# A change to a kernel

A Trainium2 kernel in Tile. Each change is traced through the code before it is run; then its result is given, and at the end why.

## The inputs

From the reference program:

~~~python
D_MODEL = 2048
BATCH = 1
SEQ = 512
DEPTH = 1
GRID_W = 64
MIX_DIM = D_MODEL
CONV_DIM = MIX_DIM // 2
NA_HEADS = 16
NA_HEAD_DIM = 64
NA_DIM = NA_HEADS * NA_HEAD_DIM
CONV_K = 31
WIN_H = 8
WIN_W = 16
IN_COLS = 2 * CONV_DIM + 3 * NA_DIM
D_FF = 5632
FFN_K = 3
EPS = 1e-6
kernel_name = "hybrid_conformer_conv_natten_convffn"
_drawn_inputs = setup_inputs
def setup_inputs(seed: int = 0) -> dict:
    key = jax.random.key(seed)
    ks = jax.random.split(key, 18)
    L = DEPTH
    def nrm(k, shape, scale):
        return jax.random.normal(k, shape, jnp.float32) * scale
    return {
        "x": nrm(ks[0], (BATCH, SEQ, D_MODEL), 1.0),
        "attn_norm_g": 1.0 + nrm(ks[1], (L, D_MODEL), 0.02),
        "w_in": nrm(ks[2], (L, D_MODEL, IN_COLS), D_MODEL ** -0.5),
        "conv_dw_w": nrm(ks[3], (L, CONV_K, CONV_DIM), CONV_K ** -0.5),
        "conv_dw_b": nrm(ks[4], (L, CONV_DIM), 0.02),
        "conv_ln_g": 1.0 + nrm(ks[5], (L, CONV_DIM), 0.02),
        "conv_ln_b": nrm(ks[6], (L, CONV_DIM), 0.02),
        "rpb": nrm(ks[7], (L, NA_HEADS, 2 * WIN_H - 1, 2 * WIN_W - 1), 0.1),
        "conv_out_g": 1.0 + nrm(ks[8], (L, CONV_DIM), 0.02),
        "na_out_g": 1.0 + nrm(ks[9], (L, NA_DIM), 0.02),
        "w_out": nrm(ks[10], (L, MIX_DIM, D_MODEL), MIX_DIM ** -0.5),
        "ffn_norm_g": 1.0 + nrm(ks[11], (L, D_MODEL), 0.02),
        "w_up": nrm(ks[12], (L, D_MODEL, 2 * D_FF), D_MODEL ** -0.5),
        "ffn_dw_w": nrm(ks[13], (L, FFN_K, 2 * D_FF), FFN_K ** -0.5),
        "ffn_dw_b": nrm(ks[14], (L, 2 * D_FF), 0.02),
        "w_down": nrm(ks[15], (L, D_FF, D_MODEL), D_FF ** -0.5),
        "final_norm_g": 1.0 + nrm(ks[16], (D_MODEL,), 0.02),
    }
def setup_inputs(seed=0):
    import zlib
    import numpy as np
    out = dict(_drawn_inputs(seed))
    spreads = {}
    factors = {'conv_dw_b': 2.711,
     'conv_ln_g': 4.234,
     'conv_ln_b': 4.912,
     'conv_out_g': 5.575,
     'na_out_g': 5.259,
     'ffn_norm_g': 5.03,
     'ffn_dw_b': 5.051,
     'final_norm_g': 2.902}
    for name, (base, spread) in spreads.items():
        noise = np.random.default_rng([zlib.crc32(name.encode()), seed]).standard_normal(out[name].shape)
        drawn = base * np.exp(spread * noise) if base else spread * noise
        out[name] = __import__('jax').numpy.asarray(drawn.astype(out[name].dtype))
    for name, factor in factors.items():
        out[name] = (out[name] * factor).astype(out[name].dtype)
    return out
~~~

## The kernel

This version passes the check below.

~~~python
from contextlib import ExitStack, contextmanager
import numpy as np
import concourse.bass as bass
import concourse.tile as tile
from concourse import mybir
from concourse.masks import make_identity
from concourse._compat import with_exitstack
F32 = mybir.dt.float32
F32R = mybir.dt.float32r
AF = mybir.ActivationFunctionType
ALU = mybir.AluOpType
AX = mybir.AxisListType
P = 128
D = 2048
S = 512
GW = 64
CONV = 1024
HEADS = 16
DH = 64
NA = 1024
CK = 31
WH = 8
WW = 16
FF = 5632
EPS = 1e-6
KD = D // P
NC_ = CONV // P
NP_ = HEADS // 2
NF = FF // P
U = 8
PAD = CK // 2
KW = 32
BLK = 16
NB = GW // BLK
KC0 = [0, 8, 24, 32]
H = S // 2
CH = 4
NCH = NF // CH
NT = 79
NR = 7
AHEAD = 3
STAT_AT = 1
TICK = 8
IDLE = 9
NW = 4
NEG = -1.0e30
ORDER = "avaaqaaqavqaaqqqqq"
NORM_AT = 3
RA_AFTER = 6
PCOLS = [("g1", KD), ("dww", NC_ * CK), ("dwb", NC_), ("lng", NC_), ("lnb", NC_), ("cog", NC_),
         ("nag", NC_), ("g2", KD), ("fww", 2 * NF * 3), ("fwb", 2 * NF), ("g3", KD)]
POFF = {}
_o = 0
for _n, _w in PCOLS:
    POFF[_n] = _o
    _o += _w
NPAR = _o
@with_exitstack
def layer(ctx: ExitStack, tc: tile.TileContext, xT, w_in, w_v, w_out, w_up, w_down, par, tab, out):
    nc = tc.nc
    consts = ctx.enter_context(tc.tile_pool(name="consts", bufs=1))
    wpool = ctx.enter_context(tc.tile_pool(name="w", bufs=3))
    tp = ctx.enter_context(tc.tile_pool(name="t", bufs=NT))
    sm = ctx.enter_context(tc.tile_pool(name="sm", bufs=2))
    dram = ctx.enter_context(tc.tile_pool(name="dram", bufs=1, space=bass.MemoryType.DRAM))
    psm = ctx.enter_context(tc.tile_pool(name="psm", bufs=3, space=bass.MemoryType.PSUM))
    psa = ctx.enter_context(tc.tile_pool(name="psa", bufs=1, space=bass.MemoryType.PSUM))
    @contextmanager
    def shifted(by):
        at = tc.cur_priority
        tc.cur_priority = max(at + by, 0)
        yield
        tc.cur_priority = at + (tc.cur_priority - max(at + by, 0))
    def t2(name, dt=F32):
        return tp.tile([P, S], dt, tag="t2k", name=name)
    def t4(shape, name):
        return wpool.tile(shape, F32, tag="raw", name=name, bufs=NR)
    pin = tc.keep_in_program_order
    g1 = consts.tile([P, KD], F32, name="g1")
    pin(nc.scalar.dma_start(g1, par[:, POFF["g1"]:POFF["g1"] + KD]))
    prm = consts.tile([P, NPAR], F32, name="prm")
    def pc(name, i):
        o = POFF[name] + i
        return prm[:, o:o + 1]
    ones = consts.tile([P, P], F32, name="ones")
    nc.vector.memset(ones, 1.0)
    ident = consts.tile([P, P], F32, name="ident")
    make_identity(nc, ident)
    def raw_unit(src, n):
        raw = t4([P, U * P], "raw")
        return raw, nc.sync.dma_start(raw[:, :n], src)
    def parts(raw, n):
        hi = wpool.tile([P, U * P], F32R, tag="whi", name="whi", bufs=NW)
        lo = wpool.tile([P, U * P], F32R, tag="wlo", name="wlo", bufs=NW)
        i = nc.scalar.activation(hi[:, :n], raw[:, :n], AF.Copy)
        j = nc.vector.tensor_sub(lo[:, :n], raw[:, :n], hi[:, :n].bitcast(F32))
        return hi, lo, i, j
    def unit(src, n):
        return parts(raw_unit(src, n)[0], n)[:2]
    def mm3(ps, w, wk, mh, ml, start, stop):
        hi, lo = w[:2]
        a = slice(wk * P, (wk + 1) * P)
        nc.tensor.matmul(ps, hi[:, a], mh, start=start, stop=False)
        nc.tensor.matmul(ps, hi[:, a], ml, start=False, stop=False)
        return nc.tensor.matmul(ps, lo[:, a], mh, start=False, stop=stop)
    steps, asteps = [], []
    def tick(behind):
        for todo in (steps, asteps):
            while todo:
                try:
                    with tc.issue_after(behind.ins):
                        next(todo[0])
                    break
                except StopIteration:
                    todo.pop(0)
    plan, made = [], []
    def weights():
        at = weights.at
        weights.at += 1
        while len(made) < min(at + 1 + AHEAD, len(plan)):
            made.append(plan[len(made)]())
        return made[at]
    weights.at = 0
    def split(src, g, name):
        h, l = t2(name + "h", F32R), t2(name + "l", F32R)
        nc.scalar.activation(h, src, AF.Copy, scale=g)
        nc.vector.scalar_tensor_tensor(l, src, g, h.bitcast(F32), op0=ALU.mult, op1=ALU.subtract)
        return h, l
    def sum_sq(acc, src, first, to=slice(0, S)):
        if first:
            nc.scalar.activation(acc, src, AF.Square)
        else:
            q = t2("sq")[:, to]
            nc.scalar.activation(q, src, AF.Square)
            nc.vector.tensor_add(acc, acc, q)
    def rsqrt_steps(accs, n, name, to=slice(0, S), keep=True, col=None):
        if not isinstance(accs, tuple):
            accs = accs,
        m = (to.stop - to.start) // P
        bank = lambda: (psa.tile([P, 2, S], F32, tag="sc", name="st")[:, 0] if col is None else
                        psa.tile([P, S], F32, tag="po", name="st"))
        ps = bank()
        for i in range(m):
            for acc in accs:
                nc.tensor.matmul(ps[:, i:i + 1], acc[:, to.start + i * P:to.start + (i + 1) * P], ones[:, 0:1],
                                 start=acc is accs[0], stop=acc is accs[-1])
        v, r, y = (sm.tile([P, S // P], F32, tag="rs" + c, name="rs" + c)[:, :m] for c in "vry")
        nc.vector.tensor_scalar(v, ps[:, :m], 1.0 / n, EPS, op0=ALU.mult, op1=ALU.add)
        nc.scalar.activation(r, v, AF.Sqrt)
        nc.vector.reciprocal(r, r)
        nc.vector.scalar_tensor_tensor(y, r, -0.5, r, op0=ALU.mult, op1=ALU.mult)
        nc.vector.tensor_mul(y, y, v)
        nc.vector.scalar_tensor_tensor(y, y, 1.5, r, op0=ALU.add, op1=ALU.mult)
        if col is not None:
            nc.vector.tensor_copy(col, y)
        dg = t2("dg")
        for i in range(m):
            nc.vector.tensor_scalar(dg[:, i * P:(i + 1) * P], ident, y[:, i:i + 1], None, op0=ALU.mult)
        yield
        ps = bank()
        nc.tensor.matmul(ps[:, :m * P], ones, dg[:, :m * P], start=True, stop=True)
        if not keep:
            return ps[:, :m * P]
        res = t2(name)
        nc.scalar.activation(res[:, to], ps[:, :m * P], AF.Copy)
        return res
    def rsqrt_value(g):
        while True:
            try:
                next(g)
            except StopIteration as e:
                return e.value
    xs, x1 = [], []
    acc1 = t2("acc1")
    early = [[], []]
    def piece(u, j, c0, c1):
        if c0 == 0:
            early[j].append((t4([P, U * P], "raw"), wpool.tile([P, U * P], F32R, tag="whi", name="whi", bufs=NW),
                             wpool.tile([P, U * P], F32R, tag="wlo", name="wlo", bufs=NW)))
        n = (NC_, 0)[j]
        raw, hi, lo = (t[:, c0 * P:c1 * P] for t in early[j][u])
        pin(nc.sync.dma_start(raw, w_in[n, :, (u * U + c0) * P:(u * U + c1) * P]))
        pin(nc.scalar.activation(hi, raw, AF.Copy))
        pin(nc.vector.tensor_sub(lo, raw, hi.bitcast(F32)))
    idle = consts.tile([P, 1], F32, name="idle")
    pin(nc.scalar.activation(idle, ones[:, 0:1], AF.Square))
    ps = psa.tile([P, S], F32, tag="po", name="idle")
    for _ in range(IDLE):
        pin(nc.tensor.matmul(ps[:, :P], ones, ones, start=True, stop=True))
    pieces = {k: [(u, j, c0, c1) for j in range(2)]
              for k, u, c0, c1 in ((0, 0, 0, 2), (2, 0, 2, 4), (4, 0, 4, 8), (6, 1, 0, 4), (9, 1, 4, 8))}
    for k in range(KD):
        x1.append(t2("x"))
        last = pin(nc.sync.dma_start(x1[k], xT[k]))
        h, l = t2("xh", F32R), t2("xl", F32R)
        pin(nc.scalar.activation(h, x1[k], AF.Copy, scale=g1[:, k:k + 1]))
        pin(nc.vector.scalar_tensor_tensor(l, x1[k], g1[:, k:k + 1], h.bitcast(F32), op0=ALU.mult, op1=ALU.subtract))
        xs.append((h, l))
        for c in pieces.get(k, ()):
            piece(*c)
    with tc.issue_after(last.ins):
        nc.sync.dma_start(prm, par)
    a_, q_ = iter(range(NC_)), iter(range(NP_))
    v_ = iter(range(2))
    for step in ORDER:
        if step == "v":
            i = next(v_)
            for u in range(KD // 2):
                plan.append(lambda i=i, u=u: unit(w_v[i, u], U * P))
            continue
        i = next(a_ if step == "a" else q_)
        for n in ((NC_ + i, i) if step == "a" else (2 * NC_ + j * NP_ + i for j in range(2))):
            for u in range(KD // U):
                plan.append(lambda n=n, u=u: unit(w_in[n, :, u * U * P:(u + 1) * U * P], U * P))
    del plan[:4]
    for half in range(2):
        for d in range(KD):
            plan.append(lambda half=half, d=d: unit(w_out[half, d], U * P))
    rstd, late = [], []
    rcol = consts.tile([P, S // P], F32, name="rcol")
    def stats1():
        for k in range(KD):
            sum_sq(acc1, x1[k], k == 0)
            if k % 4 == 3:
                yield
        for _ in range(STAT_AT):
            yield
        rstd.append((yield from rsqrt_steps(acc1, D, "rstd1", col=rcol)))
    steps.append(stats1())
    def project(n):
        ps = psm.tile([P, S], F32, tag="mm", name="pj")
        for u in range(KD // U):
            w = weights()
            for k in range(U):
                kk = u * U + k
                m = mm3(ps, w, k, xs[kk][0], xs[kk][1], kk == 0, kk == KD - 1)
                if k % TICK == TICK - 1:
                    tick(m)
            while late and rstd:
                late.pop(0)()
        return ps
    vts = []
    def project_values():
        h = len(vts)
        if h == 0:
            both = psa.tile([P, 2, S], F32, tag="sc", name="pv")
            ps = [both[:, 0], both[:, 1]] + [psm.tile([P, S], F32, tag="mm", name="pv") for _ in range(2)]
        else:
            while late:
                late.pop(0)()
            ps = ([psa.tile([P, S], F32, tag="tr", name="pv", bufs=2)] +
                  [psm.tile([P, S], F32, tag="mm", name="pv") for _ in range(3)])
        for u in range(KD // 2):
            w = weights()
            for c in range(2):
                kk = 2 * u + c
                a = slice(c * S, (c + 1) * S)
                for i in range(S // P):
                    xh, xl = (x[:, i * P:(i + 1) * P] for x in xs[kk])
                    nc.tensor.matmul(ps[i], xh, w[0][:, a], start=kk == 0, stop=False)
                    nc.tensor.matmul(ps[i], xh, w[1][:, a], start=False, stop=False)
                    m = nc.tensor.matmul(ps[i], xl, w[0][:, a], start=False, stop=kk == KD - 1)
                if h == 0:
                    tick(m)
            while late and rstd:
                late.pop(0)()
        vd = dram.tile([S, S], F32, name=f"vd{h}")
        for i in range(S // P):
            t = t2("v")
            nc.scalar.activation(t, ps[i], AF.Copy, scale=rcol[:, i:i + 1])
            nc.sync.dma_start(vd[i * P:(i + 1) * P], t)
        by = vd.rearrange("(r c) d -> r c d", c=GW)
        vt = []
        for b in range(NB):
            for ch in range(2):
                vt.append(t2("vt"))
                for r in range(4):
                    nc.sync.dma_start(vt[-1][r * KW:(r + 1) * KW], by[4 * ch + r, KC0[b]:KC0[b] + KW])
        vts.append(vt)
    def project_first():
        while len(made) < AHEAD:
            made.append(plan[len(made)]())
        both = [psa.tile([P, S], F32, tag="tr", name="pj", bufs=2) for _ in range(2)]
        for kk in range(KD):
            for j in range(2):
                m = mm3(both[j], early[j][kk // U][1:], kk % U, xs[kk][0], xs[kk][1], kk == 0, kk == KD - 1)
            if kk % 4 == 3:
                tick(m)
        return both
    ys, ypair = [], []
    def glu(i):
        pg, pv = project_first() if i == 0 else (project(NC_ + i), project(i))
        late.append(lambda: gated(i, pg, pv))
    def gated(i, pg, pv):
        g = t2("gate")
        nc.vector.tensor_mul(g, pg, rstd[0])
        nc.scalar.activation(g, g, AF.Sigmoid)
        nc.vector.tensor_mul(g, g, rstd[0])
        h = t2("ch")
        nc.vector.tensor_mul(h, pv, g)
        with shifted(600):
            if i % 2 == 0:
                ypair.append(t4([P, 2, S], "y"))
            y = ypair[-1][:, i % 2]
            o = POFF["dww"] + i * CK
            nc.vector.tensor_scalar(y, h, prm[:, o + PAD:o + PAD + 1], pc("dwb", i), op0=ALU.mult, op1=ALU.add)
            for j in range(CK):
                if j != PAD:
                    a, b = max(PAD - j, 0), S + min(PAD - j, 0)
                    nc.vector.scalar_tensor_tensor(y[:, a:b], h[:, a + j - PAD:b + j - PAD], prm[:, o + j:o + j + 1],
                                                   y[:, a:b], op0=ALU.mult, op1=ALU.add)
            ys.append(y)
    ma, ra = [], []
    def group_a():
        yield
        yield
        acc = t2("acc")
        nc.vector.tensor_add(acc, ys[0], ys[1])
        for i in range(2, NC_):
            nc.vector.tensor_add(acc, acc, ys[i])
        yield
        ps = psa.tile([P, 2, S], F32, tag="sc", name="st")[:, 0]
        nc.tensor.matmul(ps, ones, acc, start=True, stop=True)
        mu = t2("mu")
        nc.vector.tensor_scalar(mu, ps, 1.0 / CONV, None, op0=ALU.mult)
        acc = t2("acc")
        for i in range(NC_):
            nc.vector.tensor_sub(ys[i], ys[i], mu)
            sum_sq(acc, ys[i], i == 0)
        yield
        yield
        r = yield from rsqrt_steps(acc, CONV, "rln")
        acc = t2("acc")
        for i in range(NC_):
            nc.vector.tensor_mul(ys[i], ys[i], r)
            nc.scalar.activation(ys[i], ys[i], AF.Silu, scale=pc("lng", i), bias=pc("lnb", i))
            ma.append(split(ys[i], pc("cog", i), "ma"))
        for i in range(NC_):
            sum_sq(acc, ys[i], i == 0)
        for _ in range(RA_AFTER):
            yield
        ra.append((yield from rsqrt_steps(acc, CONV, "ra")))
    aos = []
    acc_na = t2("accna")
    def grid(t, c0, w):
        return t.rearrange("p (r c) -> p r c", c=GW)[:, :, c0:c0 + w]
    def qkv(p):
        got = []
        for j, nm in enumerate("qk"):
            ps = project(2 * NC_ + j * NP_ + p)
            if nm == "q":
                t = t2(nm)
                by = "p (r b c) -> p r b c"
                nc.vector.tensor_mul(t.rearrange("p (b r c) -> p r b c", b=NB, r=WH),
                                     ps.rearrange(by, b=NB, r=WH), rstd[0].rearrange(by, b=NB, r=WH))
            else:
                t = t2(nm)
                nc.vector.tensor_mul(t, ps, rstd[0])
            got.append(t)
        return got
    def attend(p, q, k):
        hps = [slice(j * DH, (j + 1) * DH) for j in range(2)]
        vt = vts[p * 2 // NP_]
        cols = [slice(p % (NP_ // 2) * P + j * DH, p % (NP_ // 2) * P + (j + 1) * DH) for j in range(2)]
        po = psa.tile([P, S], F32, tag="po", name="po")
        soft = []
        def scores(b0):
            both = psa.tile([P, 2, 2, 2 * P], F32, tag="sc", name="sc")
            for i in range(2):
                b = b0 + i
                for j, hp in enumerate(hps):
                    m = nc.tensor.matmul(both[:, j, i, :], q[hp, b * P:(b + 1) * P], grid(k, KC0[b], KW)[hp],
                                         start=True, stop=True)
                    if i or j:
                        pin(m)
            for j in range(2):
                tb = t2("tab").rearrange("p (i k) -> p i k", i=2)
                i = nc.sync.dma_start(tb, tab[2 * p + j][:, b0 // 2:b0 // 2 + 2])
                if p == 0:
                    pin(i)
                s = t2("s").rearrange("p (i k) -> p i k", i=2)
                nc.vector.scalar_tensor_tensor(s, both[:, j], DH ** -0.5, tb, op0=ALU.mult, op1=ALU.add)
                nm = sm.tile([P, 2], F32, tag="nm", name="nm")
                nc.vector.tensor_reduce(nm, s, axis=AX.X, op=ALU.max, negate=True)
                su = sm.tile([P, 2], F32, tag="su", name="su")
                for i in range(2):
                    nc.scalar.activation(s[:, i], s[:, i], AF.Exp, bias=nm[:, i:i + 1], accum_out=su[:, i:i + 1])
                nc.vector.reciprocal(su, su)
                for i in range(2):
                    nc.scalar.activation(s[:, i], s[:, i], AF.Copy, scale=su[:, i:i + 1])
                soft.append(s)
        pts = []
        def turn():
            pts.clear()
            for j in range(2):
                s = soft.pop(0)
                ps = psa.tile([P, 4, P], F32, tag="tr", name="trp", bufs=2)
                for i in range(2):
                    for ch in range(2):
                        m = nc.tensor.transpose(ps[:, 2 * i + ch, :], s[:, i, ch * P:(ch + 1) * P], ident)
                        if i or j or ch:
                            pin(m)
                pt = t2("pt").rearrange("p (c k) -> p c k", c=4)
                nc.scalar.activation(pt, ps, AF.Copy)
                pts.append(pt)
        def values(b0):
            for i in range(2):
                b = b0 + i
                for ch in range(2):
                    for j in (1, 0):
                        hp = hps[j]
                        m = nc.tensor.matmul(grid(po, b * BLK, BLK)[hp], vt[2 * b + ch][:, cols[j]],
                                             pts[j][:, 2 * i + ch, :], start=(ch == 0), stop=(ch == 1))
                        if (i, ch, j) != (0, 0, 1):
                            pin(m)
        scores(0)
        yield
        yield
        turn()
        scores(2)
        yield
        values(0)
        yield
        turn()
        yield
        values(2)
        ao = t2("ao")
        nc.scalar.activation(ao, po, AF.Copy)
        aos.append(ao)
        sum_sq(acc_na, ao, p == 0)
    p, n = -1, 0
    for step in ORDER:
        if step == "v":
            project_values()
            continue
        if step == "a":
            if n < 2:
                with tc.issue_after(last.ins):
                    glu(n)
            else:
                glu(n)
            n += 1
            continue
        p += 1
        steps.append(attend(p, *qkv(p)))
        if p == NORM_AT:
            asteps.append(group_a())
    x2 = []
    for d in range(KD):
        xk = t2("x2")
        nc.sync.dma_start(xk, xT[d])
        x2.append(xk)
    def out_half(m, read):
        for d in range(KD):
            w = weights()
            ps = psm.tile([P, S], F32, tag="mm", name="po2")
            for k in range(U):
                i = mm3(ps, w, k, m[k][0], m[k][1], k == 0, k == U - 1)
            tick(i)
            read(d, ps)
    mb, wait = [], []
    def norm_b():
        r = yield from rsqrt_steps(acc_na, NA, "rna")
        for i in range(NP_):
            nc.vector.tensor_mul(aos[i], aos[i], r)
            mb.append(split(aos[i], pc("nag", i), "mb"))
            if i % 2:
                yield
    def read_a(d, ps):
        wait.append((d, ps))
        while ra and wait:
            d, ps = wait.pop(0)
            t = t2("oa")
            nc.vector.tensor_mul(t, ps, ra[0])
            nc.vector.tensor_add(x2[d], x2[d], t)
    steps.append(norm_b())
    assert len(ma) == NC_
    out_half(ma, read_a)
    assert not steps and not asteps and not wait
    sq2 = [dram.tile([P, S], F32, name=f"sq2{i}") for i in range(2)]
    xd = [dram.tile([P, S], F32, name=f"x2d{d}") for d in range(KD)]
    comb = [[] for _ in range(7)]
    def halves(src, c):
        t = t2("xc", F32R)
        nc.scalar.activation(t[:, :H], src, AF.Copy)
        nc.vector.tensor_sub(t[:, H:], src, t[:, :H].bitcast(F32))
        comb[c].append(t)
    def after(d, ps):
        nc.vector.tensor_add(x2[d], x2[d], ps)
        nc.sync.dma_start(xd[d], x2[d])
        q = t2("sq")
        nc.scalar.activation(q, x2[d], AF.Square)
        if d < 2:
            nc.gpsimd.dma_start(sq2[d], q)
        else:
            nc.gpsimd.dma_start(sq2[d % 2], q, accum_op=ALU.add)
        if d % 2 == 0:
            return
        b = []
        for i in (d - 1, d):
            t = t2("b")
            nc.scalar.activation(t, x2[i], AF.Copy, scale=pc("g2", i))
            b += [t[:, :H], t[:, H:]]
        b11, b12, b21, b22 = b
        t = t2("t")
        t1, t2_ = t[:, :H], t[:, H:]
        nc.vector.tensor_sub(t1, b11, b12)
        nc.vector.scalar_tensor_tensor(t2_, b22, -1.0, t1, op0=ALU.mult, op1=ALU.subtract)
        t = t2("t")
        t3, t4_ = t[:, :H], t[:, H:]
        nc.vector.tensor_sub(t3, b22, b12)
        nc.vector.scalar_tensor_tensor(t4_, t2_, -1.0, b21, op0=ALU.mult, op1=ALU.subtract)
        for c, f in enumerate((t4_, t1, t3, b11, t2_, b21, b22)):
            halves(f, c)
    rstd2 = []
    fwn = consts.tile([P, 3 * NF], F32, name="fwn")
    with tc.issue_after(last.ins):
        nc.vector.tensor_scalar(fwn, prm[:, POFF["fww"] + 3 * NF:POFF["fww"] + 6 * NF], -1.0, None, op0=ALU.mult)
    def stats2():
        acc2, q = t2("acc2"), t2("sq")
        nc.sync.dma_start(acc2, sq2[0])
        nc.sync.dma_start(q, sq2[1])
        yield
        nc.vector.tensor_add(acc2, acc2, q)
        rstd2.append((yield from rsqrt_steps(acc2, D, "rstd2")))
    def factors(f):
        def load(q):
            a[q] = raw_unit(w_up[f, q], U * P)[0]
            return a[q]
        def make(c):
            if c == 0:
                return load(A22)
            if c == 1:
                a["s"] = t4([P, U * P], "ws")
                add(a["s"], load(A21), a[A22])
            elif c == 2:
                add(a[A21], a[A21], load(A11))
                return a[A21]
            elif c == 3:
                return a[A11]
            elif c == 4:
                add(a["s"], a["s"], a[A11])
            elif c == 5:
                return load(A12)
            else:
                add(a["s"], a["s"], a[A12])
            return a["s"]
        a = {}
        return [lambda c=c: parts(make(c), U * P)[:2] for c in range(7)]
    A11, A21, A22, A12 = range(4)
    add = nc.vector.tensor_add
    def down_units(c, i, at):
        n = U // CH
        if not c:
            return ()
        if c < NCH - 1:
            return {3: (4 * i,), 6: (4 * i + n,)}.get(at, ())
        return {(1, 3): (0,), (1, 6): (2,), (2, 3): (4,), (2, 6): (6,), (3, 6): range(8, KD, n)}.get((i, at), ())
    def down_weights(f0, d0):
        return w_down[:, (f0 * KD + d0 * CH) * P:(f0 * KD + d0 * CH + U) * P]
    for c in range(NCH):
        for i in range(CH):
            for at, make in enumerate(factors(c * CH + i)):
                plan.append(make)
                for d0 in down_units(c, i, at):
                    plan.append(lambda c=c, d0=d0: unit(down_weights((c - 1) * CH, d0), U * P))
    out_half(mb, after)
    steps.append(stats2())
    def up(f, between):
        def product(c):
            w = weights()
            ps = (psa.tile([P, S], F32, tag="po", name="pu") if c == 6 else
                  psm.tile([P, S], F32, tag="mm", name="pu"))
            for k in range(U):
                hi, lo = (w[i][:, k * P:(k + 1) * P] for i in range(2))
                m = comb[c][k]
                wide = lambda: nc.tensor.matmul(ps, hi, m, start=k == 0, stop=k == U - 1)
                low = lambda: nc.tensor.matmul(ps[:, H:], lo, m[:, :H], start=False, stop=False)
                if k < U - 1:
                    wide()
                    i = low()
                else:
                    low()
                    i = wide()
            tick(i)
            between(c)
            return ps[:, :H], ps[:, H:]
        def copy(to, ps):
            nc.scalar.activation(to, ps, AF.Copy)
        def pair(name):
            return t2(name).rearrange("p (i t) -> p i t", i=2)
        def both(x):
            return x.unsqueeze(1).broadcast_to([P, 2, H])
        vv, low = pair("vv"), pair("pl")
        for i in range(2):
            m, l = product(i)
            copy(vv[:, i], m)
            copy(low[:, i], l)
        m7, l = product(2)
        add(vv, vv, low)
        low = pair("pl")
        copy(low[:, 0], l)
        m1, l = product(3)
        copy(low[:, 1], l)
        uu, v = pair("uu"), pair("vl")
        u, u2 = uu[:, 0], uu[:, 1]
        add(u2, m7, low[:, 0])
        add(v, vv, both(u2))
        m6, l = product(4)
        add(u, m1, low[:, 1])
        low = pair("pl")
        copy(low[:, 0], l)
        add(u2, u, m6)
        m2, l = product(5)
        add(u2, u2, low[:, 0])
        add(v, v, both(u2))
        add(vv[:, 1], vv[:, 1], u2)
        low, g = pair("pl"), pair("g")
        copy(low[:, 0], l)
        add(g[:, 0], u, m2)
        m3, l = product(6)
        copy(low[:, 1], l)
        add(g[:, 1], vv[:, 1], m3)
        add(g, g, low)
        g, v = (t.rearrange("p i t -> p (i t)") for t in (g, v))
        return g, v
    def up_apart(f, between):
        def product(c):
            w = weights()
            ps = (psa.tile([P, S], F32, tag="po", name="pu") if c == 6 else
                  psm.tile([P, S], F32, tag="mm", name="pu"))[:, :H]
            for k in range(U):
                m = comb[c][k]
                i = mm3(ps, w, k, m[:, :H], m[:, H:], k == 0, k == U - 1)
            tick(i)
            between(c)
            return ps
        vv, v, uu, g = (t2(n).rearrange("p (i t) -> p i t", i=2) for n in ("vv", "vl", "uu", "g"))
        both = lambda x: x.unsqueeze(1).broadcast_to([P, 2, H])
        for i in range(2):
            nc.scalar.activation(vv[:, i], product(i), AF.Copy)
        u, u2 = uu[:, 0], uu[:, 1]
        add(v, vv, both(product(2)))
        nc.scalar.activation(u, product(3), AF.Copy)
        add(u2, u, product(4))
        add(v, v, both(u2))
        add(vv[:, 1], vv[:, 1], u2)
        add(g[:, 0], u, product(5))
        add(g[:, 1], vv[:, 1], product(6))
        return tuple(t.rearrange("p i t -> p (i t)") for t in (g, v))
    def conv3(a, n):
        y = t2("uy")
        o = POFF["fww"] + 3 * n
        w, o = (prm, o) if n < NF else (fwn, o - POFF["fww"] - 3 * NF)
        nc.scalar.activation(y, a, AF.Identity, scale=w[:, o + 1:o + 2], bias=pc("fwb", n))
        nc.vector.scalar_tensor_tensor(y[:, 1:], a[:, :S - 1], w[:, o:o + 1], y[:, 1:], op0=ALU.mult, op1=ALU.add)
        nc.vector.scalar_tensor_tensor(y[:, :S - 1], a[:, 1:], w[:, o + 2:o + 3], y[:, :S - 1],
                                       op0=ALU.mult, op1=ALU.add)
        return y
    def hidden(f, between):
        g, v = (up_apart if f < CH else up)(f, between)
        nc.vector.tensor_mul(g, g, rstd2[0])
        nc.vector.tensor_mul(v, v, rstd2[0])
        g, v = conv3(g, f), conv3(v, NF + f)
        nc.scalar.activation(g, g, AF.Silu)
        nc.vector.tensor_mul(g, g, v)
        return g
    def in_two(g):
        h, l = t2("hh", F32R), t2("hl", F32R)
        nc.scalar.activation(h, g, AF.Copy)
        nc.vector.tensor_sub(l, g, h.bitcast(F32))
        return h, l
    def down(hs, ds, wide=False):
        for d0 in ds:
            w = weights()
            for d in range(d0, d0 + U // CH):
                ps = (psm.tile([P, S], F32, tag="mm", name="pd") if wide and d % 5 > 1 else
                      psa.tile([P, S], F32, tag="tr", name="pd", bufs=2))
                for k in range(CH):
                    mm3(ps, w, (d - d0) * CH + k, *hs[k], k == 0, k == CH - 1)
                t = t2("pdc")
                nc.scalar.activation(t, ps, AF.Copy)
                nc.gpsimd.dma_start(xd[d], t, accum_op=ALU.add)
    pend = None
    for c in range(NCH):
        hs = []
        for i in range(CH):
            last = c == NCH - 1 and i == CH - 1
            hs.append(hidden(c * CH + i, lambda at: None if last else down(pend, down_units(c, i, at))))
        hs = [in_two(h) for h in hs]
        if not last:
            pend = hs
    n = CH
    x2, ws = [], []
    def reload(d):
        x2.append(t2("x2"))
        nc.sync.dma_start(x2[d], xd[d])
    def last_weights(d0):
        raw, _ = raw_unit(down_weights(NF - CH, d0), U * P)
        for i in range(2):
            h, l = t2("dh", F32R), t2("dl", F32R)
            o = slice(i * n * P, (i + 1) * n * P)
            nc.scalar.activation(h, raw[:, o], AF.Copy)
            nc.vector.tensor_sub(l, raw[:, o], h.bitcast(F32))
            ws.append((h, l))
    for d in range(KD // 2):
        reload(d)
    for d in down_units(NCH - 1, CH - 1, 6):
        down(pend, (d,), wide=True)
        last_weights(len(ws))
        last_weights(len(ws))
    for d in range(KD // 2, KD):
        reload(d)
    def finish(d, r, to, apart=False):
        o = t2("fin").rearrange("p (i t) -> p i t", i=2)
        for i in range(2):
            x, g = x2[d + i][:, to], pc("g3", d + i)
            if apart:
                nc.scalar.activation(x, x, AF.Copy, scale=g)
                nc.gpsimd.tensor_mul(o[:, i], x, r)
            else:
                nc.vector.scalar_tensor_tensor(o[:, i], x, g, r, op0=ALU.mult, op1=ALU.mult)
        nc.sync.dma_start(out[d:d + 2, :, to].rearrange("d p t -> p d t"), o)
    def half(to, between):
        acc = t2("acc3")
        for d in range(KD):
            ps = psm.tile([P, S], F32, tag="mm", name="pd")[:, to]
            for k in range(n):
                mm3(ps, ws[d], k, hs[k][0][:, to], hs[k][1][:, to], k == 0, k == n - 1)
            nc.vector.tensor_add(x2[d][:, to], x2[d][:, to], ps)
            if d < KD - 1:
                sum_sq(acc[:, to], x2[d][:, to], d == 0, to=to)
            else:
                q = t2("sq")
                nc.scalar.activation(q[:, to], x2[d][:, to], AF.Square)
            between(d)
        return rsqrt_steps((acc, q), D, "rstd3", to=to, keep=False)
    h0, h1 = slice(0, H), slice(H, S)
    stats, todo = half(h0, lambda d: None), list(range(0, KD, 2))
    r0 = []
    def first_half(d):
        if d == 0:
            next(stats)
        elif d == 2:
            try:
                next(stats)
            except StopIteration as e:
                r0.append(e.value)
        elif d > 2 and d % 5 != 4 and todo:
            finish(todo.pop(0), r0[0], h0)
    r = rsqrt_value(half(h1, first_half))
    assert not todo
    rb = t2("rb")[:, h1]
    nc.scalar.activation(rb, r, AF.Copy)
    for d in range(0, KD, 2):
        apart = d in (2, 8)
        finish(d, rb if apart else r, h1, apart)
def _cols(a):
    return np.asarray(a).reshape(-1, P).T
def _units(w):
    k, n = w.shape
    return w.reshape(k // P, P, n // P, P).transpose(2, 1, 0, 3).reshape(n // P, P, k)
def kernel(**inputs):
    import concourse.bacc as bacc
    from concourse.bass_utils import run_bass_kernel_spmd
    a = {n: np.asarray(v) for n, v in inputs.items()}
    xT = np.ascontiguousarray(a["x"][0].T).reshape(KD, P, S)
    w_in = np.ascontiguousarray(_units(a["w_in"][0][:, :2 * CONV + 2 * NA]))
    wv = a["w_in"][0][:, 2 * CONV + 2 * NA:].reshape(KD // 2, 2, P, 2, S)
    w_v = np.ascontiguousarray(wv.transpose(3, 0, 2, 1, 4).reshape(2, KD // 2, P, 2 * S))
    wo = a["w_out"][0]
    w_out = np.stack([_units(wo[:CONV]), _units(wo[CONV:])])
    w_up = _units(a["w_up"][0])
    wd = a["w_down"][0]
    w_down = np.concatenate([_units(wd[f * P:(f + CH) * P]).transpose(1, 0, 2).reshape(P, -1)
                             for f in range(0, NF, CH)], axis=1)
    wu = w_up.reshape(2, NF, P, KD // 2, 2, P).transpose(1, 0, 4, 2, 3, 5).reshape(NF, 4, P, U * P)
    w_up = np.ascontiguousarray(wu[:, [0, 2, 3, 1]])
    par = np.concatenate([
        _cols(a["attn_norm_g"][0]),
        a["conv_dw_w"][0].T.reshape(NC_, P, CK).transpose(1, 0, 2).reshape(P, -1),
        _cols(a["conv_dw_b"][0]), _cols(a["conv_ln_g"][0]), _cols(a["conv_ln_b"][0]),
        _cols(a["conv_out_g"][0]), _cols(a["na_out_g"][0]), _cols(a["ffn_norm_g"][0]),
        a["ffn_dw_w"][0].T.reshape(2 * NF, P, 3).transpose(1, 0, 2).reshape(P, -1),
        _cols(a["ffn_dw_b"][0]), _cols(a["final_norm_g"])], axis=1)
    rpb = a["rpb"][0]
    qr, qc = np.divmod(np.arange(P), BLK)
    kr, kc = np.divmod(np.arange(2 * P), KW)
    tab = np.full((HEADS, 3, P, 2 * P), NEG, rpb.dtype)
    for kind, b in ((0, 0), (1, 1), (2, 3)):
        c = b * BLK + qc[:, None]
        k = KC0[b] + kc[None, :]
        start = np.clip(c - WW // 2, 0, GW - WW)
        q_, k_ = np.nonzero((k >= start) & (k < start + WW))
        tab[:, kind, q_, k_] = rpb[:, kr[k_] - qr[q_] + WH - 1, (k - c)[q_, k_] + WW - 1]
    tab = np.ascontiguousarray(tab.transpose(0, 2, 1, 3))
    arrays = {"xT": xT, "w_in": w_in, "w_v": w_v, "w_out": w_out, "w_up": w_up, "w_down": w_down,
              "par": np.ascontiguousarray(par), "tab": tab}
    nc = bacc.Bacc("TRN2", target_bir_lowering=False, num_devices=1, dynamic_dma_scratch_size=1024)
    args = [nc.dram_tensor(f"in_{n}", v.shape, mybir.dt.from_np(v.dtype), kind="ExternalInput").ap()
            for n, v in arrays.items()]
    out = nc.dram_tensor("out_T", (KD, P, S), F32, kind="ExternalOutput").ap()
    with tile.TileContext(nc) as tc:
        layer(tc, *args, out)
    r = run_bass_kernel_spmd(nc, [{f"in_{n}": v for n, v in arrays.items()}], core_ids=[0])
    return np.asarray(r.results[0]["out_T"]).reshape(D, S).T[None]
~~~

## The check

Each version is built for the chip and then run in the instruction-level simulator with its race detector on. The run must end, and the outputs must be finite and agree with the reference within bounds. A version can fail by a data race, a semaphore race, a deadlock, NaN or inf, wrong values, a read of memory that it has not written, or a refusal by the build. The simulator fills memory that was never written with NaN and refuses most reads of bytes that still belong to an earlier tile. Tile gives a tile its slot at its first write; tiles of one tag take their slots in the order in which the code first writes them, while other ready work may be reordered; a deadlock over slots is found when the kernel is built.

## Change 1, to the kernel above

~~~diff
--- before.py
+++ after.py
@@ -44,9 +44,10 @@
 IDLE = 9
 NW = 4
 NEG = -1.0e30
-ORDER = "avaaqaaqavqaaqqqqq"
+ORDER = "avaaqaavqaaqaqqqqq"
 NORM_AT = 3
-RA_AFTER = 6
+PART = 4
+RA_AFTER = 1
 PCOLS = [("g1", KD), ("dww", NC_ * CK), ("dwb", NC_), ("lng", NC_), ("lnb", NC_), ("cog", NC_),
          ("nag", NC_), ("g2", KD), ("fww", 2 * NF * 3), ("fwb", 2 * NF), ("g3", KD)]
 POFF = {}
@@ -327,7 +328,8 @@
         for i in range(NC_):
             nc.vector.tensor_sub(ys[i], ys[i], mu)
             sum_sq(acc, ys[i], i == 0)
-        yield
+            if i % PART == PART - 1:
+                yield
         yield
         r = yield from rsqrt_steps(acc, CONV, "rln")
         acc = t2("acc")
@@ -335,8 +337,12 @@
             nc.vector.tensor_mul(ys[i], ys[i], r)
             nc.scalar.activation(ys[i], ys[i], AF.Silu, scale=pc("lng", i), bias=pc("lnb", i))
             ma.append(split(ys[i], pc("cog", i), "ma"))
+            if i % PART == PART - 1:
+                yield
         for i in range(NC_):
             sum_sq(acc, ys[i], i == 0)
+            if i % PART == PART - 1:
+                yield
         for _ in range(RA_AFTER):
             yield
         ra.append((yield from rsqrt_steps(acc, CONV, "ra")))
~~~

### Trace

1. The diff, hunk by hunk.
   - `ORDER` becomes "avaaqaavqaaqaqqqqq". It drives `plan`, the psm "mm" and psa "tr" banks, and `vts`.
   - `PART = 4` is new, and `RA_AFTER` goes from 6 to 1.
   - In `group_a`, one `yield` becomes a conditional yield inside the subtraction loop. `mu`, `acc` and `ys` now live across it.
   - Conditional yields enter the normalise/split loop (`r`, `acc`, `ys`, `ma`) and the square loop (`acc`, `ys`).

2. `ORDER` counts. The "a" places are 1, 3, 4, 6, 7, 10, 11, 13, which is 8. The "q" places are 5, 9, 12, 14 to 18, which is 8. The "v" places are 2 and 8. The iterators `a_`, `q_`, `v_` yield 8, 8 and 2. `plan` is built from the same string, and the first letter is still "a", so `del plan[:4]` removes the early units. The indices agree.

3. Does `vts[p * 2 // NP_]` exist when read? p=0..3 read `vts[0]` (place 2) and p=4..7 read `vts[1]` (place 8). Attend 4 is appended after place 15. Closed.

4. The second value projection takes one "tr" and three "mm" banks, without ticks. Is an attention unit or a glu left holding them? Attend 0 is appended after place 5. Places 6 and 7 give 2 projects x 2 ticks each, so 8 ticks, and attend 0 needs 6 `next` calls. It is finished. Glu 4 still holds two "mm" banks, but `while late: late.pop(0)()` emits `gated(4)`, their last reader, before the new tiles. `rstd[0]` exists, since `stats1` finished earlier. Closed.

5. `gated(4)` opens `ypair[2]` in tag "raw" there. Three units are already made, and their raw tiles have their last reads in `parts`. Two older y pairs plus this one use 3 of 7 slots, and the DVE work waits only on earlier work. No cycle.

6. Are all eight `ys` emitted before `group_a`? Glu 7 is place 13. `qkv(3)` at place 14 pops its `late` after the first unit, and `asteps.append(group_a())` follows. Yes.

7. `next` calls of `group_a`. Before: yields 1, 2, 3, then 4, 5, rstd 6, RA_AFTER 7 to 12, rstd 13, end at 14. After: 1, 2, 3; subtraction 4 (i=3), 5 (i=7); plain 6; rstd 7; split loop 8, 9; squares 10, 11; RA_AFTER 12; rstd 13; end at 14. Places 15 to 18 give 16 ticks. `ma` has 8 pairs after call 9, and `ra` is set before `out_half(ma, ...)`. The assertion on `len(ma)` holds.

8. Does `steps` drain before `assert not steps`? Attend 2 gets 4 ticks at place 13 and ends in place 14. Attend 3 starts at place 15, and a finishing tick also starts the next generator. After place 18, attend 6 has had one call. In the 16 ticks of `out_half`, attend 6 ends at tick 5, attend 7 at tick 10 (where `norm_b` starts), and `norm_b` ends at tick 15. It fits by one.

9. Values across the new yields. `mu`, `acc` and `r` are t2 tiles held by closure; Tile keeps a slot until its last access. Only `group_a` touches `ys` in that span, and each `ys[i]` is subtracted, scaled, split and squared in that order. In `sum_sq`, `first` is true only at i=0, so `acc` is written before it is added to.

10. PSUM across yields. The mean's "sc" bank is read by `tensor_scalar` into `mu` before any new yield. `rsqrt_steps` reads its first bank before its own yield and takes the second after it. Scores of an attend read "sc" inside one call. With one slot, neither is held across the interleaving.

11. Tag "t2k", 79 slots, live in code order. xs 32, `rstd1`, `acc_na`: 34. At place 18, first tick: one `vt` set 8, `ma` 16, `aos` 5 gives 63; attend 5 at its peak 7 (two pt, two s, one tab, q, k) gives 70; q6 and k6, 72; `acc`, 73. At place 17, with `sq` added, about 71. Place 16 holds only half of `ma`, with `r` and `acc`, and is lower. Two `vt` sets from place 8 cost 8 more while `ma` is empty: 34 + 16 and a few. Below 79.

12. Tag "raw": the y pairs hold 4 slots until call 11 in place 17. Weights need one raw at a time in code order, and the `factors` tiles join the plan only after `out_half(ma, ...)`. "whi" and "wlo" keep AHEAD + 1 = 4. Closed.

13. Engine legality: no new operand or instruction kind. `issue_after` wraps each resumed part with an earlier matmul, so its edges point backwards. Cross-engine waits are Tile's.

14. Weighing: no fault was found. The riskiest new access is the second half's `tensor_mul(ys[i], ys[i], r)` after a yield, with the t2k load around it; `res = t2(name)` keeps `r` private, and the 73-slot count closes it. The forecast is a pass.

Verdict before the run: it passes the check (chance of passing: 91 in 100).

### Result

The version passed the check.

## Why change 1 passed

A near version deadlocked:

~~~text
DeadlockException: Deadlock detected!
Tile po2_4194 (needed by I-4195, InstMatmult from kernel.py::104) is waiting for a slot of tag 'mm' of pool 'psm' (bufs=3); all of that tag's slots are held by po2_4025, po2_4062, po2_4136.
Tile whi_4251 (needed by I-4253, InstActivation from kernel.py::96) is waiting for a slot of tag 'whi' (without tag= or offset=, a tile's tag is its name) of pool 'w' (bufs=4); all of that tag's slots are held by whi_4021, whi_4058, whi_4132, whi_4190.
[cut]
~~~

From that version to this one:

~~~diff
--- before.py
+++ after.py
@@ -47,5 +47,5 @@
 ORDER = "avaaqaavqaaqaqqqqq"
 NORM_AT = 3
-PART = 2
+PART = 4
 RA_AFTER = 1
 PCOLS = [("g1", KD), ("dww", NC_ * CK), ("dwb", NC_), ("lng", NC_), ("lnb", NC_), ("cog", NC_),
~~~

The easiest place to break is `read_a`: it stores each product in `wait` until `ra` is filled, and those products sit in tag "mm" of `psm`, which has `bufs=3`. `tick` puts the PE work it resumes behind the product's last matmul through `issue_after`, and it runs before `read(d, ps)`. So by code order, `group_a` must end no later than the tick of d=2.

With `PART = 4` and `RA_AFTER = 1`, `group_a` has 3+2+1+1+2+2+1+1 = 13 yields and ends on call 14. Places 15 to 18 of `ORDER` give 16 calls, so `ra` is filled before `out_half(ma, read_a)` and nothing accumulates in `wait`.

With `PART = 2`, the three loops yield four times each. That makes 19 yields and an end on call 20, which is the tick after d=3. The product of d=3 needs a fourth bank while d=0 to 2 wait for `ra`, whose last work is queued behind that product's matmuls. The message shows this: `po2_4194` waits for "mm", held by `po2_4025`, `po2_4062` and `po2_4136`. The `whi_4251` wait is likely a consequence, since made weights stay unused behind the stuck product. The deciding rule comes from the code and the message.

On a chip. No chip run of this version is shown, and a pass in the simulator leaves that open.

The trace in hindsight. Step 7 decided it: end on call 14 of 16, with "`ra` is set before `out_half(ma, ...)`". Its counts recompute: 13 yields before and after the change, `steps` drained at tick 15 of 16. The trace never tied step 7 to the three "mm" banks held through `wait`, and step 14 named the t2k load and `r` as the riskiest place instead. The pass settles the open space doubts of steps 11 and 12 for the build. By count, an end on call 19 would still fit, at d=2 (not run).

To carry over. When yields are added to or removed from a generator whose result frees waiting PSUM tiles, count its calls against the ticks before and during the consumer loop, and compare the overshoot with that tag's `bufs`.
